# A change to a kernel

A Trainium2 kernel in Tile for eight cores. Each change is traced through the code before it is run; then its result is given, and at the end why.

## The inputs

From the reference program:

~~~python
D_MODEL = 1024
BATCH = 1
SEQ = 2048
DEPTH = 1
CHUNK = 64
N_META = 16
PAD_FRONT = CHUNK - N_META
NORM_EPS = 1e-6
ROPE_THETA = 10000.0
NEG_INF = -1e30
ATT_HEADS = 8
ATT_KV_HEADS = 2
ATT_GROUP = ATT_HEADS // ATT_KV_HEADS
ATT_HEAD_DIM = 64
ATT_WIDTH = ATT_HEADS * ATT_HEAD_DIM
WINDOW = 128
WINDOW_CHUNKS = WINDOW // CHUNK
GLA_HEADS = 4
GLA_DK = 64
GLA_DV = 128
GLA_WIDTH = GLA_HEADS * GLA_DV
GLA_KEY_WIDTH = GLA_HEADS * GLA_DK
GLA_GATE_RANK = 16
GLA_GATE_TAU = 16.0
MIX_WIDTH = ATT_WIDTH + GLA_WIDTH
FFN_HIDDEN = ((8 * D_MODEL + 3 * 256 - 1) // (3 * 256)) * 256
ATT_KV_WIDTH = ATT_KV_HEADS * ATT_HEAD_DIM
IN_PROJ_WIDTH = SPLIT_POINTS[-1] + GLA_GATE_RANK
kernel_name = "hymba_gla_swa_sink_hybrid"
_drawn_inputs = setup_float32
def setup_float32(seed: int = 0) -> dict:
    key = jax.random.key(0)
    ks = jax.random.split(key, 16)
    f32 = jnp.float32
    def nrm(k, shape, scale):
        return jax.random.normal(k, shape, f32) * scale
    def gain(k, shape):
        return 1.0 + 0.02 * jax.random.normal(k, shape, f32)
    return {
        "x": nrm(ks[0], (BATCH, SEQ, D_MODEL), 1.0),
        "meta_tokens": nrm(ks[1], (N_META, D_MODEL), 1.0),
        "mix_norm_g": gain(ks[2], (DEPTH, D_MODEL)),
        "w_in": nrm(ks[3], (DEPTH, D_MODEL, IN_PROJ_WIDTH), D_MODEL ** -0.5),
        "w_gla_gate": nrm(ks[4], (DEPTH, GLA_GATE_RANK, GLA_KEY_WIDTH), GLA_GATE_RANK ** -0.5),
        "b_gla_gate": nrm(ks[5], (DEPTH, GLA_KEY_WIDTH), 0.1),
        "attn_sinks": nrm(ks[6], (DEPTH, ATT_HEADS), 0.5),
        "attn_out_norm_g": gain(ks[7], (DEPTH, ATT_WIDTH)),
        "gla_out_norm_g": gain(ks[8], (DEPTH, GLA_WIDTH)),
        "w_out": nrm(ks[9], (DEPTH, MIX_WIDTH, D_MODEL), MIX_WIDTH ** -0.5),
        "ffn_norm_g": gain(ks[10], (DEPTH, D_MODEL)),
        "w_ffn_gate": nrm(ks[11], (DEPTH, D_MODEL, FFN_HIDDEN), D_MODEL ** -0.5),
        "w_ffn_up": nrm(ks[12], (DEPTH, D_MODEL, FFN_HIDDEN), D_MODEL ** -0.5),
        "w_ffn_down": nrm(ks[13], (DEPTH, FFN_HIDDEN, D_MODEL), FFN_HIDDEN ** -0.5),
        "final_norm_g": gain(ks[14], (D_MODEL,)),
    }
def setup_float32(seed=0):
    import zlib
    import numpy as np
    out = dict(_drawn_inputs(seed))
    spreads = {}
    factors = {'b_gla_gate': 3.369,
     'attn_sinks': 8.0,
     'attn_out_norm_g': 4.836,
     'gla_out_norm_g': 8.0,
     'ffn_norm_g': 4.841,
     'final_norm_g': 2.868}
    for name, (base, spread) in spreads.items():
        noise = np.random.default_rng([zlib.crc32(name.encode()), seed]).standard_normal(out[name].shape)
        drawn = base * np.exp(spread * noise) if base else spread * noise
        out[name] = __import__('jax').numpy.asarray(drawn.astype(out[name].dtype))
    for name, factor in factors.items():
        out[name] = (out[name] * factor).astype(out[name].dtype)
    return out
def setup_inputs():
    return {k: jnp.asarray(v).astype(jnp.bfloat16) for k, v in setup_float32(0).items()}
~~~

## The kernel

This version passes the check below.

~~~python
import numpy as np
import ml_dtypes
import concourse.bass as bass
from concourse import mybir
BF = mybir.dt.bfloat16
F16 = mybir.dt.float16
F32 = mybir.dt.float32
AF = mybir.ActivationFunctionType
ALU = mybir.AluOpType
AX = mybir.AxisListType
D = 1024
EPS = 1e-6
HID = 2816
NC = 8
ROWS = 256
KC = 352
UC = 272
NEG = -1e30
RK = 2 * UC + 8 + 2 * 209
FCH = 256
NCH = HID // FCH
def input_shard_spec():
    return {"x": (None, ("core_a", "core_b", "hbm"), None)}
def _tables():
    bf = ml_dtypes.bfloat16
    cst = np.zeros((128, 514), np.float32)
    cst[:, 0:128] = np.eye(128)
    for b in (0, 64):
        for d in range(32):
            cst[b + d + 32, 128 + b + d] = -1.0
            cst[b + d, 128 + b + d + 32] = 1.0
    cst[0, 386:450] = 1.0
    cst[1, 450:514] = 1.0
    tri = np.zeros((128, 130), np.float32)
    for s in range(128):
        for t in range(128):
            if s // 64 == t // 64 and s > t:
                tri[s, t] = 1.0 / 16.0
        tri[s, 128 + s // 64] = 1.0 / 16.0
    inv = (10000.0 ** (-np.arange(0, 64, 2, dtype=np.float64) / 64.0)).astype(np.float32)
    rk = np.zeros((NC, 128, RK), np.float32)
    for r in range(NC):
        pos = np.concatenate([16 + 256 * r + np.arange(256), np.arange(16)]).astype(np.float32)
        ang = np.tile(pos[None, :] * inv[:, None], (4, 1))
        rk[r, :, 0:UC] = np.cos(ang)
        rk[r, :, UC:2 * UC] = np.sin(ang)
    for r in range(NC):
        rk[r, :, 2 * UC:2 * UC + r] = 1.0
    m = rk[:, 0:2, 2 * UC + 8:].reshape(NC, 2, 2, 209)
    m[:, 0, :, 144:208] = NEG
    m[:, 1, :, 0:64] = NEG
    m[0, 0, 0, 0:64] = NEG
    rk[:, 0:2, 2 * UC + 8:] = m.reshape(NC, 2, 418)
    cst = cst.astype(bf)
    cst[:, 256:386] = tri.astype(np.float16).view(bf)
    return cst, rk.astype(bf)
def kernel(tc, ins, outs):
    nc = tc.nc
    out = outs[0][:]
    ins = {k: v[:] for k, v in ins.items()}
    cst_np, rk_np = _tables()
    cst_d = nc.inline_tensor(cst_np, name="cst_tab")
    rk_d = nc.inline_tensor(rk_np, name="rank_tab")
    xr = ins["x"].rearrange("b s d -> (b s) d")
    kpn = lambda w: w[0].rearrange("(k p) n -> p k n", p=128)
    w_in, w_out = kpn(ins["w_in"]), kpn(ins["w_out"])
    w_fg, w_fu, w_fd = kpn(ins["w_ffn_gate"]), kpn(ins["w_ffn_up"]), kpn(ins["w_ffn_down"])
    from contextlib import ExitStack
    ctx = ExitStack()
    with ctx:
        P = ctx.enter_context(tc.tile_pool(name="persist", bufs=1))
        wk = ctx.enter_context(tc.tile_pool(name="work", bufs=2))
        wf = tc.alloc_tile_pool(name="wffn", bufs=5, side="right")
        wp = tc.alloc_tile_pool(name="winpool", bufs=1)
        pm = ctx.enter_context(tc.tile_pool(name="psm", bufs=3, space=bass.MemoryType.PSUM))
        pc = ctx.enter_context(tc.tile_pool(name="psc", bufs=2, space=bass.MemoryType.PSUM))
        pt = ctx.enter_context(tc.tile_pool(name="pst", bufs=2, space=bass.MemoryType.PSUM))
        pa = ctx.enter_context(tc.tile_pool(name="psa", bufs=1, space=bass.MemoryType.PSUM))
        def mm(shape, name):
            return pm.tile(shape, F32, name=name, tag="mm")
        nc.scalar.preload_act_table_set("natural_log_exp_and_others")
        xt = [P.tile([128, D], BF, name=f"xt{i}") for i in range(2)]
        xM = P.tile([16, D], BF, name="xM")
        cst = P.tile([128, 514], BF, name="cst")
        ident, rot, tri = cst[:, 0:128], cst[:, 128:256], cst[:, 256:386].bitcast(F16)
        half = cst[0:2, 386:514]
        gsm = P.tile([8, 128], BF, name="gsm")
        gst = P.tile([16, 128], BF, name="gst")
        wz = wp.tile([128, 8, 16], BF, name="wz")
        wkg = wp.tile([128, 8, 256], BF, name="wkg")
        wvg = wp.tile([128, 8, 512], BF, name="wvg")
        wa = wp.tile([128, 8, 512], BF, name="wa")
        wq = wp.tile([128, 8, 512], BF, name="wq")
        wr = wp.tile([128, 8, 512], BF, name="wr")
        wgg = P.tile([17, 256], BF, name="wgg")
        rk = wp.tile([128, RK], BF, name="rk")
        sink = P.tile([128, 8], BF, name="sink")
        wo = P.tile([128, 8, D], BF, name="wo")
        gfin = P.tile([128, D], BF, name="gfin")
        row = lambda a: a.rearrange("(k p) -> k p", p=128)
        nc.sync.dma_start(out=xt[0][:], in_=xr[0:128, :])
        nc.scalar.dma_start(out=xt[1][:], in_=xr[128:256, :])
        nc.sync.dma_start(out=gsm[:], in_=row(ins["mix_norm_g"][0]))
        nc.scalar.dma_start(out=cst[:], in_=cst_d[:, :])
        nc.sync.dma_start(out=wkg[:], in_=w_in[:, :, 1024:1280])
        nc.scalar.dma_start(out=xM[:], in_=ins["meta_tokens"])
        spid = nc.sync.partition_id()
        nc.sync.dma_start(out=rk[:], in_=rk_d[bass.ds(spid, 1), :, :].rearrange("o p c -> (o p) c"))
        nc.sync.dma_start(out=wz[:], in_=w_in[:, :, 2304:2320])
        nc.sync.dma_start(out=wvg[:], in_=w_in[:, :, 1280:1792])
        nc.gpsimd.dma_start(out=wgg[0:16, :], in_=ins["w_gla_gate"][0])
        nc.gpsimd.dma_start(out=wgg[16:17, :], in_=ins["b_gla_gate"])
        pid = nc.gpsimd.partition_id()
        hm = nc.gpsimd.snap(pid % 4, min_val=0, max_val=3)
        prev = nc.gpsimd.snap((pid + 7) % 8, min_val=0, max_val=7)
        nc.sync.dma_start(out=wa[:], in_=w_in[:, :, 512:1024])
        nc.sync.dma_start(out=wq[:], in_=w_in[:, :, 0:512])
        nc.sync.dma_start(out=sink[:], in_=ins["attn_sinks"].to_broadcast([128, 8]))
        nc.sync.dma_start(out=wr[:], in_=w_in[:, :, 1792:2304])
        nc.sync.dma_start(out=gst[0:4, :], in_=row(ins["attn_out_norm_g"][0]))
        nc.sync.dma_start(out=gst[4:8, :], in_=row(ins["gla_out_norm_g"][0]))
        nc.sync.dma_start(out=gst[8:16, :], in_=row(ins["ffn_norm_g"][0]))
        nc.sync.dma_start(out=wo[:], in_=w_out)
        zero = P.tile([128, 512], BF, name="zero")
        nc.vector.memset(zero[:], 0.0)
        def warm(n, w=512):
            d = mm([128, 512], "warm")
            for _ in range(n):
                nc.tensor.matmul(d[:, 0:w], zero[:, 0:128], zero[:, 0:w], start=True, stop=True)
        warm(14)
        eps = P.tile([128, 1], F32, name="eps")
        nc.vector.memset(eps[:], EPS)
        expo = P.tile([128, 4], F32, name="expo")
        nc.vector.memset(expo[:], -0.5)
        def rstd_act(ss, n, scale, name, w=1):
            r = wk.tile([128, w], F32, name=name)
            nc.scalar.activation(r[0:n, :], ss, AF.Ln, bias=eps[0:n, :], scale=scale)
            nc.scalar.activation(r[0:n, :], r[0:n, :], AF.Exp, scale=-0.5)
            return r
        def rstd_pool(ss, w, scale, name):
            m = wk.tile([128, w], F32, name=name + "m")
            r = wk.tile([128, w], F32, name=name)
            nc.vector.tensor_scalar(m[:], ss, scale, EPS, ALU.mult, ALU.add)
            nc.gpsimd.tensor_tensor(r[:], m[:], expo[:, 0:w], ALU.pow)
            return r
        uT = wp.tile([128, 8, UC], BF, name="uT")
        gT = P.tile([128, 24], F32, name="gT")
        lt = P.tile([128, 8], F32, name="lt")
        nc.gpsimd.tensor_copy(lt[:], rk[:, 2 * UC:2 * UC + 8])
        def halves(src, dst, g0, n):
            ta = pt.tile([128, 4, 128], BF, name="ta", tag="tr")
            tb = pc.tile([128, 4, 128], BF, name="tb", tag="sc")
            for k in range(4):
                nc.tensor.transpose(ta[:, k, 0:n], src(k), ident[0:n, 0:n])
            for k in range(4):
                nc.tensor.transpose(tb[:, k, 0:n], src(4 + k), ident[0:n, 0:n])
            for k in range(4):
                nc.scalar.activation(dst[:, 4 + k], tb[:, k, 0:n], AF.Copy, scale=gT[:, g0 + 4 + k:g0 + 5 + k])
            nc.vector.tensor_tensor(dst[:, 0:4], ta[:, :, 0:n], gT[:, g0:g0 + 4].unsqueeze(2).to_broadcast([128, 4, n]), ALU.mult)
        def norm_in(xx, n, c0):
            junk = wk.tile([128, D], BF, name="junk")
            s2 = wk.tile([128, 2], F32, name="s2")
            ss = wk.tile([128, 1], F32, name="ss")
            nc.scalar.activation(junk[0:n, 0:512], xx[:, 0:512], AF.Square, accum_out=s2[0:n, 0:1])
            nc.vector.scalar_tensor_tensor(junk[0:n, 512:D], xx[:, 512:D], 1.0, xx[:, 512:D], ALU.mult, ALU.mult, accum_out=s2[0:n, 1:2])
            nc.vector.tensor_tensor(ss[0:n, :], s2[0:n, 0:1], s2[0:n, 1:2], ALU.add)
            rs = rstd_act(ss[0:n, :], n, 1.0 / D, "rsx")
            u = wk.tile([128, D], BF, name="u", tag="u")
            nc.vector.tensor_scalar(u[0:n, :], xx[:], rs[0:n, 0:1], None, ALU.mult)
            halves(lambda k: u[0:n, 128 * k:128 * k + 128], uT[:, :, c0:c0 + n], 0, n)
        gps = pc.tile([128, 8], BF, name="gps", tag="sc")
        nc.tensor.transpose(gps[:], gsm[:], ident[0:8, 0:8])
        nc.vector.tensor_copy(gT[:, 0:8], gps[:])
        norm_in(xt[0], 128, 0)
        norm_in(xt[1], 128, 128)
        norm_in(xM, 16, 256)
        own = [uT[:, :, 0:128], uT[:, :, 128:256]]
        wkvM = wp.tile([128, 8, 192], BF, name="wkvM")
        wggM = P.tile([17, 64], BF, name="wggM")
        nc.gpsimd.tensor_copy(wggM[:], wgg[:, bass.ds(hm * 64, 64)])
        nc.gpsimd.tensor_copy(wkvM[:, :, 0:64], wkg[:, :, bass.ds(hm * 64, 64)])
        nc.gpsimd.tensor_copy(wkvM[:, :, 64:192], wvg[:, :, bass.ds(hm * 128, 128)])
        kp = mm([128, 2, 256], "kp")
        for i in range(2):
            for k in range(8):
                nc.tensor.matmul(kp[:, i, :], own[i][:, k, :], wkg[:, k, :], start=k == 0, stop=k == 7)
        zT = wp.tile([17, UC], BF, name="zT")
        nc.vector.memset(zT[:], 1.0)
        zp = pc.tile([16, UC], F32, name="zp", tag="sc")
        for k in range(8):
            nc.tensor.matmul(zp[:], wz[:, k, :], uT[:, k, :], start=k == 0, stop=k == 7)
        nc.vector.tensor_copy(zT[0:16, :], zp[:])
        la = wp.tile([128, 2, 256], F16, name="la")
        laM = wp.tile([16, 64], F16, name="laM")
        def log_gate(gp, dst, n, w):
            t = wk.tile([128, 512], F32, name="lg_t")
            nc.scalar.activation(t[0:n, 0:w], gp, AF.Abs)
            nc.scalar.activation(t[0:n, 0:w], t[0:n, 0:w], AF.Exp, scale=-1.0)
            nc.scalar.activation(t[0:n, 0:w], t[0:n, 0:w], AF.Ln, bias=1.0)
            nc.vector.scalar_tensor_tensor(dst, gp, 0.0, t[0:n, 0:w], ALU.min, ALU.subtract)
        flat = lambda a: a.rearrange("p a b -> p (a b)")
        gp = pc.tile([128, 2, 256], F32, name="gp", tag="sc")
        for i in range(2):
            nc.tensor.matmul(gp[:, i, :], zT[:, 128 * i:128 * i + 128], wgg[:], start=True, stop=True)
        gpM = pa.tile([16, 64], F32, name="gpM", tag="acc")
        nc.tensor.matmul(gpM[:], zT[:, 256:272], wggM[:], start=True, stop=True)
        log_gate(flat(gp[:]), flat(la[:]), 128, 512)
        log_gate(gpM[:], laM[:], 16, 64)
        vg = wp.tile([128, 2, 512], BF, name="vg")
        for i in range(2):
            vp = mm([128, 512], "vp")
            for k in range(8):
                nc.tensor.matmul(vp[:], own[i][:, k, :], wvg[:, k, :], start=k == 0, stop=k == 7)
            nc.scalar.copy(vg[:, i, :], vp[:])
        kvM = pc.tile([16, 192], F32, name="kvM", tag="sc")
        for k in range(8):
            nc.tensor.matmul(kvM[:], uT[:, k, 256:272], wkvM[:, k, :], start=k == 0, stop=k == 7)
        vgM = wp.tile([16, 128], BF, name="vgM")
        nc.scalar.copy(vgM[:], kvM[:, 64:192])
        dp = mm([128, 512], "dp")
        nc.tensor.matmul(dp[:], tri[:, 0:128], flat(la[:]), start=True, stop=True)
        dpM = pa.tile([16, 64], F32, name="dpM", tag="acc")
        nc.tensor.matmul(dpM[:], tri[0:16, 0:16], laM[:], start=True, stop=True)
        ap_ = pt.tile([128, 2, 4], F32, name="ap_", tag="tr")
        for j in range(2):
            for i in range(2):
                nc.tensor.matmul(ap_[:, j, 2 * i:2 * i + 2], la[:, i, 128 * j:128 * j + 128], tri[:, 128:130],
                                 start=True, stop=True)
        ed = wp.tile([128, 512], BF, name="ed")
        nc.scalar.activation(ed[:], dp[:], AF.Exp)
        edM = wp.tile([16, 64], BF, name="edM")
        nc.scalar.activation(edM[:], dpM[:], AF.Exp)
        ac = P.tile([128, 2, 4], F32, name="ac")
        nc.scalar.activation(ac[:], ap_[:], AF.Exp)
        kd = wp.tile([128, 2, 256], BF, name="kd")
        nc.vector.tensor_tensor(flat(kd[:]), flat(kp[:]), ed[:], ALU.mult)
        kdM = wp.tile([16, 64], BF, name="kdM")
        nc.vector.tensor_tensor(kdM[:], kvM[:, 0:64], edM[:], ALU.mult)
        pay = P.tile([128, 516], BF, name="pay")
        cosT, sinT = rk[:, 0:UC], rk[:, UC:2 * UC]
        mk = rk[0:2, 2 * UC + 8:].rearrange("p (a b) -> p a b", a=2)
        ones = wp.tile([1, 128], BF, name="ones")
        nc.vector.memset(ones[:], 1.0)
        kT = wp.tile([128, 2, KC], BF, name="kT")
        qT = wp.tile([128, 4, 256], BF, name="qT")
        wk2 = wp.tile([128, 8, 2, 2, 64], BF, name="wk2")
        for dup in range(2):
            nc.gpsimd.tensor_copy(wk2[:, :, :, dup, :], wa[:, :, 0:128].rearrange("p k (g c) -> p k g c", g=2))
        def rope(src_ps, w, adds, scale=1.0):
            raw = wk.tile([128, UC], BF, name="raw")
            nc.scalar.mul(raw[:, 0:w], src_ps, scale)
            rp = pc.tile([128, UC], F32, name="rp", tag="sc")
            nc.tensor.matmul(rp[:, 0:w], rot, raw[:, 0:w], start=True, stop=True)
            t1 = wk.tile([128, UC], BF, name="t1")
            t2 = wk.tile([128, UC], BF, name="t2")
            nc.vector.tensor_tensor(t1[:, 0:w], raw[:, 0:w], cosT[:, 0:w], ALU.mult)
            nc.vector.tensor_tensor(t2[:, 0:w], rp[:, 0:w], sinT[:, 0:w], ALU.mult)
            for dst, sel in adds:
                nc.vector.tensor_tensor(dst, sel(t1), sel(t2), ALU.add)
        for g in range(2):
            kap = mm([128, UC], "kap")
            for k in range(8):
                nc.tensor.matmul(kap[:], wk2[:, k, g].rearrange("p a c -> p (a c)"), uT[:, k, :], start=k == 0, stop=k == 7)
            kv_ = kT[:, g, 64:352].rearrange("p (a b) -> p a b", a=2)
            rope(kap[:], UC, [
                (kv_[:, :, 16:144], lambda t: t[:, 0:256].rearrange("p (a b) -> p a b", a=2)),
                (kv_[:, :, 0:16], lambda t: t[:, 256:272].unsqueeze(1).to_broadcast([128, 2, 16]))])
        nc.vector.tensor_copy(pay[:, 260:388].rearrange("p (g c) -> p g c", g=2), kT[:, :, 288:352])
        vap = mm([128, 3, 128], "vap")
        for e, (c0, n) in enumerate(((128, 128), (0, 128), (256, 16))):
            for k in range(8):
                nc.tensor.matmul(vap[0:n, e, :], uT[:, k, c0:c0 + n], wa[:, k, 128:256], start=k == 0, stop=k == 7)
        vt = P.tile([128, 2, 2, 65], BF, name="vt")
        ve = P.tile([80, 2, 2, 65], BF, name="ve")
        nc.vector.memset(vt[:, :, :, 64:65], 1.0)
        nc.vector.memset(ve[:, :, :, 64:65], 1.0)
        hd = lambda a: a.rearrange("p (g d) -> p g d", g=2)
        for i in range(2):
            nc.scalar.copy(vt[:, i, :, 0:64], hd(vap[:, i, :]))
            nc.scalar.copy(ve[64:80, i, :, 0:64], hd(vap[0:16, 2, :]))
        nc.scalar.copy(ve[0:64, 0, :, 0:64], hd(vap[64:128, 1, :]))
        nc.scalar.copy(pay[0:64, 388:516], vap[64:128, 0, :])
        dsp = [pc.tile([128, 2, 2, 128], F32, name=f"dsp{c}", tag="sc") for c in range(2)]
        for i in range(2):
            for j in range(2):
                for hh in range(2):
                    h = 2 * j + hh
                    for c in range(2):
                        nc.tensor.matmul(dsp[c][64 * hh:64 * hh + 64, i, j, :],
                                         kd[64 * c:64 * c + 64, i, 64 * h:64 * h + 64],
                                         vg[64 * c:64 * c + 64, i, 128 * h:128 * h + 128], start=True, stop=True)
        smp = pa.tile([128, 128], F32, name="smp", tag="acc")
        nc.tensor.matmul(smp[64:128, :], kdM[:], vgM[:], start=True, stop=True)
        nc.scalar.copy(pay[64:128, 388:516], smp[64:128, :])
        Lc = P.tile([128, 4, 2, 128], F32, name="Lc")
        Ac = P.tile([128, 2, 4], F32, name="Ac")
        nc.scalar.copy(Lc[:, 0], dsp[0][:, 0])
        nc.vector.tensor_copy(Ac[:, :, 0:1], ac[:, :, 0:1])
        for n in range(1, 4):
            for j in range(2):
                nc.vector.scalar_tensor_tensor(Lc[:, n, j, :], Lc[:, n - 1, j, :], ac[:, j, n:n + 1],
                                               dsp[n % 2][:, n // 2, j, :], ALU.mult, ALU.add)
            nc.vector.tensor_tensor(Ac[:, :, n:n + 1], Ac[:, :, n - 1:n], ac[:, :, n:n + 1], ALU.mult)
        nc.vector.tensor_copy(pay[:, 0:256], flat(Lc[:, 3]))
        at_ = flat(Ac[:, :, 3:4])
        nc.vector.tensor_copy(pay[:, 256:258], at_)
        nc.vector.tensor_tensor(pay[:, 258:260], at_, pay[:, 256:258], ALU.subtract)
        allp = P.tile([128, 8, 516], BF, name="allp")
        with tc.collective(replica_groups=[list(range(8))], shared_outs=[allp[:]], sems=1) as cc:
            (recv,) = cc.sems
            inc = cc.remote_dma_broadcast_einops(allp[:], pay[:], remote_sem=recv, repeat="R p f -> S p R f")
            cc.wait_inc(recv, inc, acquire=[allp[:]])
        chunks = {}
        def load_chunk(q):
            wgt = wf.tile([128, 8, FCH], BF, name="wgt")
            wut = wf.tile([128, 8, FCH], BF, name="wut")
            if q < 5:
                nc.gpsimd.tensor_copy(wgt[0:1, 0, 0:1], pay[0:1, 0:1])
                nc.gpsimd.tensor_copy(wut[0:1, 0, 0:1], pay[0:1, 0:1])
            nc.sync.dma_start(out=wgt[:], in_=w_fg[:, :, FCH * q:FCH * q + FCH])
            nc.sync.dma_start(out=wut[:], in_=w_fu[:, :, FCH * q:FCH * q + FCH])
            chunks[q] = (wgt, wut)
        for q in range(5):
            load_chunk(q)
        Lb = P.tile([128, 4, 2, 128], BF, name="Lb")
        nc.gpsimd.tensor_copy(Lb[:], Lc[:])
        gps = pc.tile([128, 16], BF, name="gps", tag="sc")
        nc.tensor.transpose(gps[:], gst[:], ident[0:16, 0:16])
        nc.vector.tensor_copy(gT[:, 8:24], gps[:])
        order = ctx.enter_context(ExitStack())
        E = mybir.EngineType
        order.enter_context(tc.manual_schedule(engines={E.PE, E.DVE, E.Activation, E.Pool}))
        qps = {}
        def q_mm(j):
            qps[j] = mm([128, 256], "qp")
            for k in range(8):
                nc.tensor.matmul(qps[j][:], wq[:, k, 128 * j:128 * j + 128], uT[:, k, 0:256], start=k == 0, stop=k == 7)
        def q_rope(j):
            rope(qps[j][:], 256, [(qT[:, j, :], lambda t: t[:, 0:256])], 0.125)
        qg = P.tile([128, 2, 256], BF, name="qg")
        sr = P.tile([128, 2, 512], BF, name="sr")
        def qg_mm(j):
            p = mm([128, 256], "qgp")
            for k in range(8):
                nc.tensor.matmul(p[:], wa[:, k, 256 + 128 * j:384 + 128 * j], uT[:, k, 0:256], start=k == 0, stop=k == 7)
            return p
        def qg_copy(p, j):
            nc.scalar.mul(qg[:, j, :], p[:], 0.125)
        def r_mm(p, i, ks):
            if p is None:
                p = mm([128, 512], "rp_")
            for k in ks:
                nc.tensor.matmul(p[:], own[i][:, k, :], wr[:, k, :], start=k == 0, stop=k == 7)
            return p
        def silu_r(p, i):
            rc = wk.tile([128, 512], BF, name="rc")
            nc.vector.tensor_scalar(rc[:], p[:], -40.0, None, ALU.max)
            t = wk.tile([128, 512], F32, name="lg_t")
            nc.scalar.activation(t[:], rc[:], AF.Exp, scale=-1.0)
            yield
            nc.scalar.activation(t[:], t[:], AF.Ln, bias=1.0)
            yield
            nc.scalar.activation(t[:], t[:], AF.Exp, scale=-1.0)
            nc.gpsimd.tensor_tensor(sr[:, i, :], t[:], rc[:], ALU.mult)
            yield
        attn = [P.tile([128, 512], BF, name=f"attn{i}") for i in range(2)]
        es = [P.tile([128, 8], F32, name=f"es{i}") for i in range(2)]
        sps_, pes, nms, ptps, ptss, ots = {}, {}, {}, {}, {}, {}
        pair = lambda a, hb: a.rearrange("p (e a) -> p a e", a=2)[:, hb]
        def where(i):
            return 1 - i // 4, (i // 2) % 2, i % 2
        def a_s(i):
            p, b4, hb = where(i)
            sp = sps_[i] = pc.tile([128, 2, 209], F32, name="sp", tag="sc")
            rows = slice(64 * hb, 64 * hb + 64)
            nc.tensor.matmul(sp[:], half, mk[:, p, :].unsqueeze(1).to_broadcast([2, 2, 209]), start=True, stop=False)
            nc.tensor.matmul(sp[:, :, 208], ones[:], pair(sink[0:1, 4 * b4:4 * b4 + 4], hb), start=False, stop=False)
            for e in range(2):
                nc.tensor.matmul(sp[:, e, 0:208], qT[rows, 2 * b4 + e, 128 * p:128 * p + 128],
                                 kT[rows, b4, 144 * p:144 * p + 208], start=False, stop=e == 1)
        def a_m(i):
            nms[i] = wk.tile([128, 2], F32, name="nm", bufs=4)
            nc.vector.tensor_reduce(nms[i][:], sps_[i][:], axis=AX.X, op=ALU.max, negate=True)
        def a_e(i):
            p, b4, hb = where(i)
            pe = pes[i] = wk.tile([128, 2, 209], BF, name="pe", bufs=4)
            for e in range(2):
                nc.scalar.activation(pe[:, e, :], sps_[i][:, e, :], AF.Exp, bias=nms[i][:, e:e + 1])
            nc.gpsimd.tensor_copy(pair(es[p][:, 4 * b4:4 * b4 + 4], hb), pe[:, :, 208])
        def a_t(i):
            p, b4, hb = where(i)
            if hb == 0:
                ptps[i // 2] = pt.tile([128, 4, 2, 128], BF, name="ptp", tag="tr")
            ptp = ptps[i // 2]
            for e in range(2):
                nc.tensor.transpose(ptp[0:80, hb + 2 * e, 0, :], pes[i][:, e, 0:80], ident)
                nc.tensor.transpose(ptp[:, hb + 2 * e, 1, :], pes[i][:, e, 80:208], ident)
        def a_c(b):
            ptp = ptps[b]
            pts = ptss[b] = wk.tile([128, 4, 2, 128], BF, name="pts", tag="pts")
            nc.vector.tensor_copy(pts[0:80, :, 0, :], ptp[0:80, :, 0, :])
            nc.vector.tensor_copy(pts[:, :, 1, :], ptp[:, :, 1, :])
        def a_o(b):
            p, b4, _ = where(2 * b)
            vi = 1 - p
            ots[b] = mm([128, 4, 65], "ot1") if b4 else pa.tile([128, 4, 65], F32, name="ot0", tag="acc")
            for s in range(4):
                nc.tensor.matmul(ots[b][:, s, :], ptss[b][:, s, 1, :], vt[:, vi, b4, :], start=True, stop=False)
                nc.tensor.matmul(ots[b][:, s, :], ptss[b][0:80, s, 0, :], ve[:, vi, b4, :], start=False, stop=True)
        def a_f(p):
            at = wk.tile([128, 512], BF, name="at")
            rd = wk.tile([128, 8], F32, name="rd")
            o = [ots[2 - 2 * p], ots[3 - 2 * p]]
            for b4 in range(2):
                c = slice(4 * b4, 4 * b4 + 4)
                nc.vector.tensor_tensor(es[p][:, c], es[p][:, c], o[b4][:, :, 64], ALU.add)
            nc.vector.reciprocal(rd[:], es[p][:])
            for b4 in range(2):
                nc.vector.tensor_tensor(at[:, 256 * b4:256 * b4 + 256].rearrange("p (h d) -> p h d", h=4), o[b4][:, :, 0:64],
                                        rd[:, 4 * b4:4 * b4 + 4].unsqueeze(2).to_broadcast([128, 4, 64]), ALU.mult)
            sqa = wk.tile([128, 512], BF, name="sqa")
            ssa = wk.tile([128, 1], F32, name="ssa")
            nc.scalar.activation(sqa[:], at[:], AF.Square, accum_out=ssa[:])
            rsa = rstd_act(ssa[:], 128, 1.0 / 512, "rsa")
            yield
            nc.vector.tensor_scalar(attn[p][:], at[:], rsa[:, 0:1], None, ALU.mult)
            yield
        S0 = P.tile([128, 2, 128], BF, name="S0")
        qA = P.tile([128, 2, 4, 64], BF, name="qA")
        def halo():
            nc.gpsimd.tensor_copy(kT[:, :, 0:64], allp[:, bass.ds(prev, 1), 260:388].rearrange("p o (g c) -> p (o g) c", g=2))
            nc.gpsimd.tensor_copy(ve[0:64, 1, :, 0:64], allp[0:64, bass.ds(prev, 1), 388:516].rearrange("p o (g d) -> p (o g) d", g=2))
        def meta_state():
            for h in range(4):
                hh = h % 2
                nc.gpsimd.tensor_copy(S0[64 * hh:64 * hh + 64, h // 2, :], allp[64:128, h, 388:516])
        def q_decay():
            nc.gpsimd.tensor_tensor(qA[:], qg[:].rearrange("p j (n c) -> p j n c", n=4),
                                    Ac[:].unsqueeze(3).to_broadcast([128, 2, 4, 64]), ALU.mult)
        Am = P.tile([128, 8, 2], F32, name="Am")
        W = P.tile([128, 8, 2], F32, name="W")
        runs = [P.tile([128, 9, 2], F32, name=f"run{d}") for d in range(4)]
        for t in runs:
            nc.vector.memset(t[:], 1.0)
        ltb = lt[:].unsqueeze(2).to_broadcast([128, 8, 2])
        def weights():
            nc.vector.tensor_tensor(Am[:], allp[:, :, 256:258], allp[:, :, 258:260], ALU.add)
            nc.vector.scalar_tensor_tensor(Am[:], Am[:], -1.0, ltb, ALU.add, ALU.mult)
            nc.vector.tensor_scalar(runs[0][:, 0:8, :], Am[:], 1.0, None, ALU.add)
            for x, d in enumerate((1, 2, 4)):
                a, b = runs[x], runs[x + 1]
                nc.vector.tensor_tensor(b[:, 0:9 - d], a[:, 0:9 - d], a[:, d:9], ALU.mult)
                if d > 1:
                    nc.vector.tensor_copy(b[:, 9 - d:8], a[:, 9 - d:8])
            nc.vector.tensor_tensor(W[:, 0:7], runs[3][:, 1:8], ltb[:, 0:7], ALU.mult)
        dg = P.tile([128, 2, 8, 128], BF, name="dg")
        Sin = P.tile([128, 2, 128], BF, name="Sin")
        def diag(rs):
            for r in rs:
                for j in range(2):
                    w = W[:, r, j:j + 1] if r < 7 else runs[3][:, 0, j:j + 1]
                    nc.vector.tensor_scalar(dg[:, j, r, :], ident, w, None, ALU.mult)
        sin_ps = []
        def s_in_mm():
            ps = mm([128, 2, 128], "sps")
            sin_ps.append(ps)
            for j in range(2):
                for r in range(8):
                    nc.tensor.matmul(ps[:, j, :], dg[:, j, r, :], allp[:, r, 128 * j:128 * j + 128] if r < 7 else S0[:, j, :],
                                     start=r == 0, stop=r == 7)
        def s_in_copy():
            nc.vector.tensor_copy(Sin[:], sin_ps[0][:])
        og = [P.tile([128, 512], BF, name=f"og{i}") for i in range(2)]
        ops = {}
        def g_mm(p):
            op = ops[p] = [mm([128, 2, 128], f"op{hh}") for hh in range(2)]
            for hh in range(2):
                rows = slice(64 * hh, 64 * hh + 64)
                for c in range(2):
                    n = 2 * p + c
                    for j in range(2):
                        o = op[hh][64 * c:64 * c + 64, j, :]
                        nc.tensor.matmul(o, qg[rows, j, 64 * n:64 * n + 64], Lb[rows, n, j, :], start=True, stop=False)
                        nc.tensor.matmul(o, qA[rows, j, n, :], Sin[rows, j, :], start=False, stop=True)
        def g_f(p):
            sso = wk.tile([128, 4], F32, name="sso")
            sq = wk.tile([128, 4, 128], BF, name="sqo")
            for h in range(4):
                nc.scalar.activation(sq[:, h, :], ops[p][h % 2][:, h // 2, :], AF.Square, accum_out=sso[:, h:h + 1])
            rso = rstd_act(sso[:], 128, 1.0 / 128, "rso", 4)
            yield
            for h in range(4):
                c = slice(128 * h, 128 * h + 128)
                nc.vector.scalar_tensor_tensor(og[p][:, c], ops[p][h % 2][:, h // 2, :], rso[:, h:h + 1], sr[:, p, c], ALU.mult, ALU.mult)
            yield
        h1 = [P.tile([128, D], F32, name=f"h1_{i}") for i in range(2)]
        u2T = P.tile([128, 8, 256], BF, name="u2T")
        mTs = [P.tile([128, 8, 128], BF, name=f"mT{i}") for i in range(2)]
        def m_a(p):
            ta = pt.tile([128, 4, 128], BF, name="ta", tag="tr")
            for k in range(4):
                nc.tensor.transpose(ta[:, k, :], attn[p][:, 128 * k:128 * k + 128], ident)
            nc.vector.tensor_tensor(mTs[p][:, 0:4], ta[:], gT[:, 8:12].unsqueeze(2).to_broadcast([128, 4, 128]), ALU.mult)
        def m_b(p):
            tb = pc.tile([128, 4, 128], BF, name="tb", tag="sc")
            for k in range(4):
                nc.tensor.transpose(tb[:, k, :], og[p][:, 128 * k:128 * k + 128], ident)
            for k in range(4):
                nc.scalar.activation(mTs[p][:, 4 + k], tb[:, k, :], AF.Copy, scale=gT[:, 12 + k:13 + k])
        s2s = [P.tile([128, 2], F32, name=f"s2_{i}") for i in range(2)]
        def w_o(p, f):
            c = slice(512 * f, 512 * f + 512)
            hp = mm([128, 512], "hp")
            for k in range(8):
                nc.tensor.matmul(hp[:], mTs[p][:, k, :], wo[:, k, c], start=k == 0, stop=k == 7)
            nc.vector.tensor_tensor(h1[p][:, c], hp[:], xt[p][:, c], ALU.add)
            junk = wk.tile([128, D], BF, name="junk")
            nc.scalar.activation(junk[:, c], h1[p][:, c], AF.Square, accum_out=s2s[p][:, f:f + 1])
        def u_2(p):
            ss = wk.tile([128, 1], F32, name="ss")
            nc.vector.tensor_tensor(ss[:], s2s[p][:, 0:1], s2s[p][:, 1:2], ALU.add)
            r2 = rstd_act(ss[:], 128, 1.0 / D, "rsx")
            u2 = wk.tile([128, D], BF, name="u2", tag="u")
            nc.vector.tensor_scalar(u2[:, 0:512], h1[p][:, 0:512], r2[:, 0:1], None, ALU.mult)
            nc.scalar.mul(u2[:, 512:D], h1[p][:, 512:D], r2[:, 0:1])
            return u2
        def u_t(p, u2):
            halves(lambda k: u2[:, 128 * k:128 * k + 128], u2T[:, :, 128 * p:128 * p + 128], 16, 128)
        q_mm(0)
        q_mm(1)
        q_rope(0)
        q_mm(2)
        q_rope(1)
        q_mm(3)
        q_rope(2)
        g0 = qg_mm(0)
        q_rope(3)
        qg_copy(g0, 0)
        a_s(0)
        a_m(0)
        a_s(1)
        a_e(0)
        a_m(1)
        g1 = qg_mm(1)
        a_e(1)
        qg_copy(g1, 1)
        q_decay()
        a_t(0)
        a_s(2)
        a_m(2)
        r1 = r_mm(None, 1, range(0, 4))
        halo()
        a_e(2)
        a_t(1)
        a_c(0)
        a_s(3)
        a_m(3)
        weights()
        meta_state()
        r_mm(r1, 1, range(4, 8))
        a_e(3)
        s1 = silu_r(r1, 1)
        next(s1)
        a_t(2)
        a_o(0)
        diag(range(0, 4))
        a_s(4)
        next(s1)
        a_t(3)
        a_c(1)
        a_m(4)
        next(s1)
        diag(range(4, 8))
        a_s(5)
        a_e(4)
        a_o(1)
        a_m(5)
        s_in_mm()
        f1 = a_f(1)
        next(f1)
        s_in_copy()
        a_t(4)
        a_s(6)
        g_mm(1)
        a_e(5)
        g1f = g_f(1)
        next(g1f)
        next(f1)
        a_m(6)
        a_t(5)
        a_c(2)
        a_s(7)
        r0 = r_mm(None, 0, range(0, 4))
        next(g1f)
        a_e(6)
        m_a(1)
        a_o(2)
        a_m(7)
        m_b(1)
        r_mm(r0, 0, range(4, 8))
        a_e(7)
        a_t(6)
        a_t(7)
        a_c(3)
        s0 = silu_r(r0, 0)
        next(s0)
        next(s0)
        next(s0)
        w_o(1, 0)
        a_o(3)
        g_mm(0)
        f0 = a_f(0)
        next(f0)
        g0f = g_f(0)
        next(g0f)
        next(f0)
        next(g0f)
        w_o(1, 1)
        m_a(0)
        m_b(0)
        w_o(0, 0)
        ua = u_2(1)
        u_t(1, ua)
        w_o(0, 1)
        ub = u_2(0)
        nc.scalar.preload_act_table_set("silu_and_others")
        wp.release()
        fp = tc.alloc_tile_pool(name="ffnpool", bufs=1, reuse_waits="tile")
        hT = fp.tile([128, 22, 256], BF, name="hT")
        wd = fp.tile([128, 22, D], BF, name="wd")
        nc.sync.dma_start(out=wd[:, 0:11, :], in_=w_fd[:, 0:11, :])
        nc.sync.dma_start(out=wd[:, 11:22, :], in_=w_fd[:, 11:22, :])
        nc.sync.dma_start(out=gfin[:], in_=ins["final_norm_g"].rearrange("(o d) -> o d", o=1).to_broadcast([128, D]))
        def gu_mm(gu, q, b, rows):
            for half_, w in enumerate(chunks[q]):
                for k in range(8):
                    nc.tensor.matmul(gu[:, half_, rows], w[:, k, 128 * b:128 * b + 128], u2T[:, k, rows], start=k == 0, stop=k == 7)
        def gu_f(gu, q, b):
            sg = wk.tile([128, 256], BF, name="sg")
            nc.scalar.activation(sg[:], gu[:, 0, :], AF.Silu)
            nc.vector.tensor_tensor(hT[:, 2 * q + b, :], gu[:, 1, :], sg[:], ALU.mult)
        first4 = [(q, b) for q in range(2) for b in range(2)]
        gus = [mm([128, 2, 256], "gu") for _ in range(3)] + [pa.tile([128, 2, 256], F32, name="gu", tag="acc")]
        for gu, (q, b) in zip(gus, first4):
            gu_mm(gu, q, b, slice(128, 256))
        u_t(0, ub)
        for gu, (q, b) in zip(gus, first4):
            gu_mm(gu, q, b, slice(0, 128))
            gu_f(gu, q, b)
        order.close()
        for q in range(2, NCH):
            if q >= 5:
                load_chunk(q)
            for b in range(FCH // 128):
                gu = mm([128, 2, 256], "gu")
                gu_mm(gu, q, b, slice(0, 256))
                gu_f(gu, q, b)
        wf.release()
        ep = tc.alloc_tile_pool(name="everypool", bufs=1, side="right", reuse_waits="tile")
        every = [ep.tile([128, 8, D], BF, name=f"every{p}") for p in range(2)]
        ov = out.rearrange("b (r i p) d -> i p (b r) d", r=8, i=2)
        for p in range(2):
            s2 = wk.tile([128, 2], F32, name="s2")
            for f in range(2):
                c = slice(512 * f, 512 * f + 512)
                dn = pc.tile([128, 512], F32, name="dn", tag="sc")
                for k in range(22):
                    nc.tensor.matmul(dn[:], hT[:, k, 128 * p:128 * p + 128], wd[:, k, c], start=k == 0, stop=k == 21)
                nc.vector.tensor_tensor(h1[p][:, c], dn[:], h1[p][:, c], ALU.add)
                junk = wk.tile([128, D], BF, name="junk")
                nc.scalar.activation(junk[:, c], h1[p][:, c], AF.Square, accum_out=s2[:, f:f + 1])
            ss = wk.tile([128, 1], F32, name="ss")
            nc.vector.tensor_tensor(ss[:], s2[:, 0:1], s2[:, 1:2], ALU.add)
            r3 = rstd_pool(ss[:], 1, 1.0 / D, "r3")
            ob = wk.tile([128, D], BF, name="ob", tag="u")
            nc.vector.scalar_tensor_tensor(ob[:], h1[p][:], r3[:, 0:1], gfin[:], ALU.mult, ALU.mult)
            with tc.collective(replica_groups=[list(range(8))], shared_outs=[every[p][:]], sems=1) as cc:
                (recv,) = cc.sems
                inc = cc.remote_dma_broadcast_einops(every[p][:], ob[:], remote_sem=recv, repeat="R p f -> S p R f")
                cc.wait_inc(recv, inc, acquire=[every[p][:]])
            nc.sync.dma_start(out=ov[p], in_=every[p][:])
        ep.release()
        fp.release()
~~~

## The check

Each version is built for the chip and then run in the instruction-level simulator with its race detector on. The run must end, and the outputs must be finite and agree with the reference within bounds. A version can fail by a data race, a semaphore race, a deadlock, NaN or inf, wrong values, a read of memory that it has not written, or a refusal by the build. The simulator fills memory that was never written with NaN and refuses most reads of bytes that still belong to an earlier tile. Tile gives a tile its slot at its first write; tiles of one tag take their slots in the order in which the code first writes them, while other ready work may be reordered; a deadlock over slots is found when the kernel is built.

## Change 1, to the kernel above

~~~diff
--- before.py
+++ after.py
@@ -85,7 +85,8 @@
         ident, rot, tri = cst[:, 0:128], cst[:, 128:256], cst[:, 256:386].bitcast(F16)
         half = cst[0:2, 386:514]
         gsm = P.tile([8, 128], BF, name="gsm")
-        gst = P.tile([16, 128], BF, name="gst")
+        gst = P.tile([12, 128], BF, name="gst")
+        ggl = P.tile([128, 512], BF, name="ggl")
         wz = wp.tile([128, 8, 16], BF, name="wz")
         wkg = wp.tile([128, 8, 256], BF, name="wkg")
         wvg = wp.tile([128, 8, 512], BF, name="wvg")
@@ -118,8 +119,8 @@
         nc.sync.dma_start(out=sink[:], in_=ins["attn_sinks"].to_broadcast([128, 8]))
         nc.sync.dma_start(out=wr[:], in_=w_in[:, :, 1792:2304])
         nc.sync.dma_start(out=gst[0:4, :], in_=row(ins["attn_out_norm_g"][0]))
-        nc.sync.dma_start(out=gst[4:8, :], in_=row(ins["gla_out_norm_g"][0]))
-        nc.sync.dma_start(out=gst[8:16, :], in_=row(ins["ffn_norm_g"][0]))
+        nc.sync.dma_start(out=ggl[:], in_=ins["gla_out_norm_g"].to_broadcast([128, 512]))
+        nc.sync.dma_start(out=gst[4:12, :], in_=row(ins["ffn_norm_g"][0]))
         nc.sync.dma_start(out=wo[:], in_=w_out)
         zero = P.tile([128, 512], BF, name="zero")
         nc.vector.memset(zero[:], 0.0)
@@ -144,19 +145,19 @@
             nc.gpsimd.tensor_tensor(r[:], m[:], expo[:, 0:w], ALU.pow)
             return r
         uT = wp.tile([128, 8, UC], BF, name="uT")
-        gT = P.tile([128, 24], F32, name="gT")
+        gT = P.tile([128, 20], F32, name="gT")
         lt = P.tile([128, 8], F32, name="lt")
         nc.gpsimd.tensor_copy(lt[:], rk[:, 2 * UC:2 * UC + 8])
         def halves(src, dst, g0, n):
-            ta = pt.tile([128, 4, 128], BF, name="ta", tag="tr")
-            tb = pc.tile([128, 4, 128], BF, name="tb", tag="sc")
-            for k in range(4):
+            ta = pt.tile([128, 5, 128], BF, name="ta", tag="tr")
+            tb = pc.tile([128, 3, 128], BF, name="tb", tag="sc")
+            for k in range(3):
+                nc.tensor.transpose(tb[:, k, 0:n], src(5 + k), ident[0:n, 0:n])
+            for k in range(5):
                 nc.tensor.transpose(ta[:, k, 0:n], src(k), ident[0:n, 0:n])
-            for k in range(4):
-                nc.tensor.transpose(tb[:, k, 0:n], src(4 + k), ident[0:n, 0:n])
-            for k in range(4):
-                nc.scalar.activation(dst[:, 4 + k], tb[:, k, 0:n], AF.Copy, scale=gT[:, g0 + 4 + k:g0 + 5 + k])
-            nc.vector.tensor_tensor(dst[:, 0:4], ta[:, :, 0:n], gT[:, g0:g0 + 4].unsqueeze(2).to_broadcast([128, 4, n]), ALU.mult)
+            for k in range(3):
+                nc.scalar.activation(dst[:, 5 + k], tb[:, k, 0:n], AF.Copy, scale=gT[:, g0 + 5 + k:g0 + 6 + k])
+            nc.vector.tensor_tensor(dst[:, 0:5], ta[:, :, 0:n], gT[:, g0:g0 + 5].unsqueeze(2).to_broadcast([128, 5, n]), ALU.mult)
         def norm_in(xx, n, c0):
             junk = wk.tile([128, D], BF, name="junk")
             s2 = wk.tile([128, 2], F32, name="s2")
@@ -324,9 +325,9 @@
             load_chunk(q)
         Lb = P.tile([128, 4, 2, 128], BF, name="Lb")
         nc.gpsimd.tensor_copy(Lb[:], Lc[:])
-        gps = pc.tile([128, 16], BF, name="gps", tag="sc")
-        nc.tensor.transpose(gps[:], gst[:], ident[0:16, 0:16])
-        nc.vector.tensor_copy(gT[:, 8:24], gps[:])
+        gps = pc.tile([128, 12], BF, name="gps", tag="sc")
+        nc.tensor.transpose(gps[:], gst[:], ident[0:12, 0:12])
+        nc.vector.tensor_copy(gT[:, 8:20], gps[:])
         order = ctx.enter_context(ExitStack())
         E = mybir.EngineType
         order.enter_context(tc.manual_schedule(engines={E.PE, E.DVE, E.Activation, E.Pool}))
@@ -355,13 +356,15 @@
         def silu_r(p, i):
             rc = wk.tile([128, 512], BF, name="rc")
             nc.vector.tensor_scalar(rc[:], p[:], -40.0, None, ALU.max)
+            rg = wk.tile([128, 512], BF, name="rg")
+            nc.gpsimd.tensor_tensor(rg[:], rc[:], ggl[:], ALU.mult)
             t = wk.tile([128, 512], F32, name="lg_t")
             nc.scalar.activation(t[:], rc[:], AF.Exp, scale=-1.0)
             yield
             nc.scalar.activation(t[:], t[:], AF.Ln, bias=1.0)
             yield
             nc.scalar.activation(t[:], t[:], AF.Exp, scale=-1.0)
-            nc.gpsimd.tensor_tensor(sr[:, i, :], t[:], rc[:], ALU.mult)
+            nc.gpsimd.tensor_tensor(sr[:, i, :], t[:], rg[:], ALU.mult)
             yield
         attn = [P.tile([128, 512], BF, name=f"attn{i}") for i in range(2)]
         es = [P.tile([128, 8], F32, name=f"es{i}") for i in range(2)]
@@ -399,7 +402,7 @@
             ptp = ptps[b]
             pts = ptss[b] = wk.tile([128, 4, 2, 128], BF, name="pts", tag="pts")
             nc.vector.tensor_copy(pts[0:80, :, 0, :], ptp[0:80, :, 0, :])
-            nc.vector.tensor_copy(pts[:, :, 1, :], ptp[:, :, 1, :])
+            (nc.scalar.copy if b < 2 else nc.vector.tensor_copy)(pts[:, :, 1, :], ptp[:, :, 1, :])
         def a_o(b):
             p, b4, _ = where(2 * b)
             vi = 1 - p
@@ -437,22 +440,22 @@
         def q_decay():
             nc.gpsimd.tensor_tensor(qA[:], qg[:].rearrange("p j (n c) -> p j n c", n=4),
                                     Ac[:].unsqueeze(3).to_broadcast([128, 2, 4, 64]), ALU.mult)
-        Am = P.tile([128, 8, 2], F32, name="Am")
         W = P.tile([128, 8, 2], F32, name="W")
-        runs = [P.tile([128, 9, 2], F32, name=f"run{d}") for d in range(4)]
+        Ar = P.tile([128, 8, 2], F32, name="Ar")
+        runs = [P.tile([128, 16, 2], F32, name=f"run{d}") for d in range(4)]
+        notlt = P.tile([128, 8], F32, name="notlt")
         for t in runs:
             nc.vector.memset(t[:], 1.0)
-        ltb = lt[:].unsqueeze(2).to_broadcast([128, 8, 2])
+        nc.vector.tensor_scalar(notlt[:], lt[:], -1.0, 1.0, ALU.mult, ALU.add)
+        wide = lambda a: a[:].unsqueeze(2).to_broadcast([128, 8, 2])
         def weights():
-            nc.vector.tensor_tensor(Am[:], allp[:, :, 256:258], allp[:, :, 258:260], ALU.add)
-            nc.vector.scalar_tensor_tensor(Am[:], Am[:], -1.0, ltb, ALU.add, ALU.mult)
-            nc.vector.tensor_scalar(runs[0][:, 0:8, :], Am[:], 1.0, None, ALU.add)
+            tt = nc.gpsimd.tensor_tensor
+            tt(Ar[:], allp[:, :, 256:258], allp[:, :, 258:260], ALU.add)
+            tt(Ar[:], Ar[:], wide(lt), ALU.mult)
+            tt(runs[0][:, 0:8], Ar[:], wide(notlt), ALU.add)
             for x, d in enumerate((1, 2, 4)):
-                a, b = runs[x], runs[x + 1]
-                nc.vector.tensor_tensor(b[:, 0:9 - d], a[:, 0:9 - d], a[:, d:9], ALU.mult)
-                if d > 1:
-                    nc.vector.tensor_copy(b[:, 9 - d:8], a[:, 9 - d:8])
-            nc.vector.tensor_tensor(W[:, 0:7], runs[3][:, 1:8], ltb[:, 0:7], ALU.mult)
+                tt(runs[x + 1][:, 0:8], runs[x][:, 0:8], runs[x][:, d:8 + d], ALU.mult)
+            tt(W[:], runs[3][:, 1:9], wide(lt), ALU.mult)
         dg = P.tile([128, 2, 8, 128], BF, name="dg")
         Sin = P.tile([128, 2, 128], BF, name="Sin")
         def diag(rs):
@@ -462,7 +465,7 @@
                     nc.vector.tensor_scalar(dg[:, j, r, :], ident, w, None, ALU.mult)
         sin_ps = []
         def s_in_mm():
-            ps = mm([128, 2, 128], "sps")
+            ps = pt.tile([128, 2, 128], F32, name="sps", tag="tr")
             sin_ps.append(ps)
             for j in range(2):
                 for r in range(8):
@@ -473,7 +476,7 @@
         og = [P.tile([128, 512], BF, name=f"og{i}") for i in range(2)]
         ops = {}
         def g_mm(p):
-            op = ops[p] = [mm([128, 2, 128], f"op{hh}") for hh in range(2)]
+            op = ops[p] = [mm([128, 2, 128], f"op{hh}") if p else pc.tile([128, 2, 128], F32, name=f"op{hh}", tag="sc") for hh in range(2)]
             for hh in range(2):
                 rows = slice(64 * hh, 64 * hh + 64)
                 for c in range(2):
@@ -502,11 +505,10 @@
                 nc.tensor.transpose(ta[:, k, :], attn[p][:, 128 * k:128 * k + 128], ident)
             nc.vector.tensor_tensor(mTs[p][:, 0:4], ta[:], gT[:, 8:12].unsqueeze(2).to_broadcast([128, 4, 128]), ALU.mult)
         def m_b(p):
-            tb = pc.tile([128, 4, 128], BF, name="tb", tag="sc")
+            tb = (pc if p else pt).tile([128, 4, 128], BF, name="tb", tag="sc" if p else "tr")
             for k in range(4):
                 nc.tensor.transpose(tb[:, k, :], og[p][:, 128 * k:128 * k + 128], ident)
-            for k in range(4):
-                nc.scalar.activation(mTs[p][:, 4 + k], tb[:, k, :], AF.Copy, scale=gT[:, 12 + k:13 + k])
+            nc.scalar.copy(mTs[p][:, 4:8], tb[:])
         s2s = [P.tile([128, 2], F32, name=f"s2_{i}") for i in range(2)]
         def w_o(p, f):
             c = slice(512 * f, 512 * f + 512)
@@ -525,101 +527,101 @@
             nc.scalar.mul(u2[:, 512:D], h1[p][:, 512:D], r2[:, 0:1])
             return u2
         def u_t(p, u2):
-            halves(lambda k: u2[:, 128 * k:128 * k + 128], u2T[:, :, 128 * p:128 * p + 128], 16, 128)
+            halves(lambda k: u2[:, 128 * k:128 * k + 128], u2T[:, :, 128 * p:128 * p + 128], 12, 128)
         q_mm(0)
         q_mm(1)
         q_rope(0)
         q_mm(2)
         q_rope(1)
         q_mm(3)
-        q_rope(2)
-        g0 = qg_mm(0)
-        q_rope(3)
-        qg_copy(g0, 0)
         a_s(0)
         a_m(0)
         a_s(1)
         a_e(0)
         a_m(1)
-        g1 = qg_mm(1)
+        q_rope(2)
+        g0 = qg_mm(0)
         a_e(1)
-        qg_copy(g1, 1)
-        q_decay()
+        q_rope(3)
+        qg_copy(g0, 0)
         a_t(0)
         a_s(2)
         a_m(2)
         r1 = r_mm(None, 1, range(0, 4))
-        halo()
         a_e(2)
         a_t(1)
         a_c(0)
         a_s(3)
         a_m(3)
-        weights()
-        meta_state()
         r_mm(r1, 1, range(4, 8))
-        a_e(3)
         s1 = silu_r(r1, 1)
         next(s1)
+        a_e(3)
+        halo()
+        weights()
         a_t(2)
         a_o(0)
-        diag(range(0, 4))
-        a_s(4)
+        g1 = qg_mm(1)
         next(s1)
+        next(s1)
+        qg_copy(g1, 1)
+        meta_state()
+        q_decay()
         a_t(3)
         a_c(1)
+        a_s(4)
         a_m(4)
-        next(s1)
+        diag(range(0, 4))
+        r0 = r_mm(None, 0, range(0, 4))
+        a_e(4)
+        a_s(5)
+        a_o(1)
         diag(range(4, 8))
-        a_s(5)
-        a_e(4)
-        a_o(1)
-        a_m(5)
-        s_in_mm()
         f1 = a_f(1)
         next(f1)
+        r_mm(r0, 0, range(4, 8))
+        s_in_mm()
         s_in_copy()
+        s0 = silu_r(r0, 0)
+        next(s0)
+        a_m(5)
         a_t(4)
         a_s(6)
         g_mm(1)
-        a_e(5)
         g1f = g_f(1)
         next(g1f)
         next(f1)
+        a_e(5)
         a_m(6)
+        next(g1f)
+        m_a(1)
         a_t(5)
         a_c(2)
         a_s(7)
-        r0 = r_mm(None, 0, range(0, 4))
-        next(g1f)
+        m_b(1)
         a_e(6)
-        m_a(1)
+        a_m(7)
+        next(s0)
+        next(s0)
         a_o(2)
-        a_m(7)
-        m_b(1)
-        r_mm(r0, 0, range(4, 8))
+        a_t(6)
         a_e(7)
-        a_t(6)
+        w_o(1, 0)
         a_t(7)
         a_c(3)
-        s0 = silu_r(r0, 0)
-        next(s0)
-        next(s0)
-        next(s0)
-        w_o(1, 0)
+        g_mm(0)
         a_o(3)
-        g_mm(0)
         f0 = a_f(0)
-        next(f0)
         g0f = g_f(0)
         next(g0f)
         next(f0)
+        w_o(1, 1)
         next(g0f)
-        w_o(1, 1)
+        next(f0)
+        ua = u_2(1)
+        m_b(0)
         m_a(0)
-        m_b(0)
         w_o(0, 0)
-        ua = u_2(1)
         u_t(1, ua)
         w_o(0, 1)
         ub = u_2(0)
~~~

### Trace

1. The diff by hunk.
 - `gst` becomes [12, 128]; `ggl` [128, 512] BF is new, in pool `persist`.
 - The loads on `nc.sync` change: `ggl` by broadcast, `gst[4:12, :]` from `ffn_norm_g`.
 - `gT` becomes 20 wide; `halves` splits 5/3 between `ta` (tag `tr`) and `tb` (tag `sc`).
 - The gain transpose yields 12 columns, into `gT[:, 8:20]`.
 - `silu_r` adds `rg` (pool `work`) and a Pool multiply by `ggl`.
 - `a_c` copies one half on Activation for `b < 2`.
 - `weights` moves to Pool, with `Ar`, `notlt` and `runs` 16 long.
 - `s_in_mm` takes `tr` instead of `mm`; `g_mm(0)` takes `sc`; `m_b(0)` takes `tr`, `m_b(1)` stays in `sc`, and the copy becomes one `nc.scalar.copy`.
 - `u_t` uses gain base 12; the call order is rearranged.

2. Gains. Does every gain column have a writer? `gst` rows 0:4 hold the attention gain and rows 4:12 the eight FFN rows, all 12 loaded. The transpose with `ident[0:12, 0:12]` gives [128, 12], copied to `gT[:, 8:20]`. `m_a` reads 8:12. `u_t` with g0 = 12 reads 12:17 in the vector multiply and 17:20 in the three activations. In `norm_in`, g0 = 0 reads 0:5 and 5:8, inside the `gT[:, 0:8]` copy. All columns are written.

3. `halves`. `ta` is 5 × 128 × 2 = 1280 bytes, inside one 2 KiB bank. `src(5 + k)` for k = 0, 1, 2 reads chunks 5 to 7, and `src(k)` reads 0 to 4. All eight chunks land once.

4. `ggl` and `rg`. The gain multiplied `og` after the transpose; now it multiplies `rc`, which goes into `sr` and then `og`. Column 128h + c of `og` meets gain element 128h + c, so the mathematics is kept. The extra bf16 rounding of `rg` is small. Pool reads `rc`, `ggl`, `t` and `rg`, all in SBUF, so the skill's rule that GpSimd cannot reach PSUM is kept.

5. `weights`. Previously A' = 1 + (A − 1)·lt; now it is A·lt + (1 − lt), the same. `runs[x][:, d:8 + d]` for d = 1, 2, 4 ends at 9, 10, 12, inside 16. Entries 8 to 15 are 1.0 from `nc.vector.memset(t[:], 1.0)`. So `runs[3][:, r]` is the product from r to 7. `W` takes entries 1:9, with entry 8 equal to 1; `diag` uses W for r < 7 and `runs[3][:, 0]` for r = 7. `lt` is written by Pool before `notlt` reads it. The values hold. All the operands are SBUF.

6. New SBUF space is about 1 KiB for `ggl`, 2 KiB for two `rg`, and a few hundred bytes more. The growth is small and the total cannot be formed here.

7. Slots of PSUM under the new order. `tc.manual_schedule(engines={E.PE, E.DVE, E.Activation, E.Pool})` is open until `order.close()`, so each of these engines follows the written order. The question for each tag is whether any tile is first written while all slots are held by tiles whose last readers stand behind a dependent of that write.

8. Tag `sc` (2 slots), beginning. `q_rope(0)` and `q_rope(1)` each use and free an `rp`. `a_s(0)` takes sp0 and `a_s(1)` takes sp1. `a_e(0)` frees sp0. `q_rope(2)` takes the free slot while sp1 lives, and the slot is free again after t2. `a_e(1)` frees sp1, then `q_rope(3)` runs. `a_s(0)` and `a_s(1)` read `qT` j = 0, 1, already written by the first two ropes; `a_s(2)` reads j = 2, 3, after `q_rope(3)`. These close.

9. Tag `sc`, middle. sp2 is freed by `a_e(2)`, sp3 by `a_e(3)`, sp4 by `a_e(4)`; `a_s(5)` takes sp5. `halo()` precedes `a_s(4)`, which is the first to read `kT` columns 0:64. `a_s(6)` takes sp6 while sp5 lives: two slots held. `g_mm(1)` uses `mm`. `a_e(5)` frees sp5, leaving sp6. `a_m(6)` reads sp6, but its other reader, `a_e(6)`, is still ahead.

10. Tag `sc`, the next calls as written: `m_a(1)`, `a_t(5)`, `a_c(2)`, `a_s(7)`, `m_b(1)`, `a_e(6)`, `a_m(7)`. `a_s(7)` takes the slot of sp5 for sp7. Now sp6 and sp7 hold both slots. `m_b(1)` has p = 1, so `tb = (pc if p else pt).tile(...)` is in pool `psc`, tag `sc`: a third tile. Can it get a slot?

11. sp7 is released only after `a_m(7)` and `a_e(7)`, both later. sp6 is released only after `a_e(6)`: `nc.scalar.activation(pe[:, e, :], sps_[i][:, e, :], AF.Exp, ...)` on Activation. Before `a_e(6)` in the Activation order stands `nc.scalar.copy(mTs[p][:, 4:8], tb[:])` from `m_b(1)`. That copy reads `tb`, whose transposes on PE need a slot.

12. The cycle: the PE transposes into `tb` need sp6 released; that needs `a_e(6)`; `a_e(6)` is behind the copy on Activation; the copy needs the transposes. `tc.manual_schedule` keeps Activation in the written order, so nothing lets `a_e(6)` pass the copy. In the old order `a_e(6)` came before `m_b(1)`, leaving just sp7 held, which is why the old order had a slot.

13. Could another slot serve? `psc` has `bufs=2`, and the tag `sc` is its only tag. `qps`, `sps` and `op0`/`op1` of p = 1 are elsewhere, so none of their releases help. The cycle stands.

14. The remaining tags, briefly. `tr`: sps is freed by `s_in_copy` before `a_t(4)`; `m_a(1)` takes the second slot beside ptp2. `mm`: r0 and ot1 together are two, then op0 and op1 two. `acc`: ot0 is freed in `a_f(1)` before `a_o(2)`. `g_mm(0)` takes both `sc` slots after `a_e(7)`, and `u_t(1, ua)` follows the last read of op. No fault in these.

15. Weighing. Numbers and operands hold; the sole fault is the circular wait among sp6, `tb` and the Activation order. It does not depend on timing while the order is fixed, and the slot scheduler should meet it when the kernel is built, before any run. The forecast is a deadlock.

Verdict before the run: it deadlocks (chance of passing: 4 in 100).

### Result

The version was refused by the build.

~~~text
ValueError: Not enough space for pool "winpool" with 59.1875 kb per partition, max_allocated=0 in MemoryType.SB. There was 59.15625 kb per partition left
Pool allocated at kernel.py:88
~~~

## Trying a fix

"winpool" needs 59.1875 kb and finds 59.15625 left: 32 bytes short. Its own tiles are unchanged, so the earlier pools grew: `ggl` 1024, two `rg` 2048, four `runs` from 72 bytes (padded to 96) to 128, `notlt` 32; `Am` and `Ar` cancel, and `gT` stays at 96 once padded. That is 3232 bytes. A repair must supply 32. `weights` reads `runs` only up to 8 + 4 = 12, so length 12 (96 bytes) saves 128 without dropping any used entry, whereas `ggl` and `rg` carry the change. Behind this stands the fault of steps 10 to 13: `m_b(1)` needs an `sc` slot while `sp` 6 and 7 hold both. `a_e(6)` placed before it supplies one.

~~~diff
--- before.py
+++ after.py
@@ -443,5 +443,5 @@
         W = P.tile([128, 8, 2], F32, name="W")
         Ar = P.tile([128, 8, 2], F32, name="Ar")
-        runs = [P.tile([128, 16, 2], F32, name=f"run{d}") for d in range(4)]
+        runs = [P.tile([128, 12, 2], F32, name=f"run{d}") for d in range(4)]
         notlt = P.tile([128, 8], F32, name="notlt")
         for t in runs:
@@ -599,6 +599,6 @@
         a_c(2)
         a_s(7)
+        a_e(6)
         m_b(1)
-        a_e(6)
         a_m(7)
         next(s0)
~~~

The 128 bytes saved cover the missing 32 and leave 96. `runs[x][:, d:8 + d]` ends at 12 and `W` reads up to 9, so all slices fit and the tail stays 1.0. With `a_e(6)` ahead of the copy, `tb` takes the slot of sp6 beside sp7, and `g_mm(0)` gets both slots after `a_e(7)`. The remaining risk is a slot wait elsewhere in the new order; a recount of `mm`, `tr` and `acc` finds none. Chance of passing: 90 in 100.

The patched version passed the check.

The run confirms that the patched version builds and keeps its values; it was not run on a chip. Both hunks ran together. The move of `a_e(6)` changes no tile size, so the space fault is cured by the cut of `runs`; whether the move was needed was not tested. It gives up only the placing of the copy in `m_b(1)` ahead of `a_e(6)`. By the code, `m_b(1)` could take `tb` from `pt` instead.

## Why change 1 failed

The deciding rule is pool capacity: a pool gets what the earlier pools leave, with each tile rounded up to 32 bytes and each tag counted once per buffer: two in `work`, but four for `nm` and `pe`, which pass `bufs=4`. That limit is the build's own; the Trainium skill's SBUF page gives about 208 KiB usable per partition. Before the change, 3,200 spare bytes protected these lines.

For the circular wait the rule is that a tag's slot passes on only after its last reader. Under `tc.manual_schedule` that reader must not stand, on its engine, behind work that needs the tile waiting for the slot, unless another slot of the tag can come free. Before the change, `a_e(6)` stood ahead of `m_b(1)`.

On a chip. The build refuses this version, so no program exists and nothing reaches a chip.

The trace in hindsight. Step 6 went wrong: "The growth is small and the total cannot be formed here." Every `tile(...)` shape and `bufs` is printed. With 32-byte rounding, `persist` takes 76,160 bytes, `work` 35,136, `wffn` 40,960 and `winpool` 60,608. Together that is 212,864, 128 below 208 KiB, and "about 208 KiB" leaves no safe margin there. The step assumed slack without adding up the pools, though its growth of about 3 KiB was roughly right.

Steps 9 to 13 follow a circular wait that looks sound by the printed order. No run showed it: the build stopped at the pool, and the patched version already has `a_e(6)` before `m_b(1)`. It is likely a real second fault. Step 15 was false to call that wait the sole fault, and the verdict of a deadlock named the wrong failure.

To carry over. When a change adds SBUF tiles to a kernel with large persistent pools, sum the pools that are open at the same time in bytes, with 32-byte rounding and each tag multiplied by its `bufs`, before judging the schedule. A new tag in a two-buffer pool costs twice its size, unless its tile passes its own `bufs`.
